# A change to a kernel

A Trainium2 kernel in Tile. Each change is traced through the code before it is run; then its result is given, and at the end why.

## The inputs

From the reference program:

~~~python
D_MODEL = 1024
BATCH = 1
SEQ = 512
DEPTH = 1
N_HEADS = 16
HEAD_DIM = 64
N_KV = 4
GROUP = N_HEADS // N_KV
ROPE_DIM = HEAD_DIM // 4
ROPE_THETA = 500000.0
CMP_BLOCK = 32
CMP_STRIDE = 16
CMP_HIDDEN = 4 * HEAD_DIM
SEL_BLOCK = 64
SEL_TOPK = 16
WINDOW = 512
Q_BLOCK = 128
CONV_DIM = D_MODEL
CONV_WIDTH = 31
D_FF = ((8 * D_MODEL // 3 + 255) // 256) * 256
EPS = 1e-6
kernel_name = "hybrid_nsa_conformer_gated_block"
SPLIT_SIZES = [N_HEADS * HEAD_DIM] + [N_KV * HEAD_DIM] * 6 + [3 * N_HEADS, CONV_DIM, CONV_DIM, D_MODEL, D_MODEL]
IN_COLS = sum(SPLIT_SIZES)
_first_inputs = setup_inputs
_narrow_inputs = setup_inputs
~~~

The reference program's inputs, by name, type and shape:

~~~text
x: float32 [1, 512, 1024]
positions: int32 [1, 512]
norm_mix_g: float32 [1024]
w_in: float32 [1024, 6704]
cmp_k_pos: float32 [32, 64]
cmp_k_w1: float32 [2048, 256]
cmp_k_w2: float32 [256, 64]
cmp_v_pos: float32 [32, 64]
cmp_v_w1: float32 [2048, 256]
cmp_v_w2: float32 [256, 64]
conv_w: float32 [31, 1, 1024]
conv_b: float32 [1024]
conv_norm_g: float32 [1024]
conv_norm_b: float32 [1024]
w_conv_out: float32 [1024, 1024]
b_conv_out: float32 [1024]
w_out: float32 [1024, 1024]
norm_ffn_g: float32 [1024]
w_ffn_gate: float32 [1024, 2816]
w_ffn_up: float32 [1024, 2816]
w_ffn_down: float32 [2816, 1024]
norm_final_g: float32 [1024]
~~~

## The kernel

This version passes the check below.

~~~python
import math
from contextlib import ExitStack
import concourse.bass as bass
import concourse.tile as tile
from concourse import mybir
from concourse._compat import with_exitstack
from concourse.masks import make_identity
F32 = mybir.dt.float32
F32R = mybir.dt.float32r
BF = mybir.dt.bfloat16
I32 = mybir.dt.int32
AF = mybir.ActivationFunctionType
OP = mybir.AluOpType
AX = mybir.AxisListType
PSUM = bass.MemoryType.PSUM
D = 1024
S = 512
KT = D // 128
NT = S // 128
DFF = 2816
FT = DFF // 128
TAPS = 31
NCMP = 32
THETA = 500000.0
EPS = 1e-6
NEG = -1e30
TWO_PI = 2.0 * math.pi
C_Q, C_KC, C_VC, C_KS, C_VS, C_KW, C_VW = 0, 1024, 1280, 1536, 1792, 2048, 2304
C_GN, C_UA, C_UB, C_GA, C_GC = 2560, 2608, 3632, 4656, 5680
@with_exitstack
def hybrid_block(
    ctx: ExitStack,
    tc: tile.TileContext,
    x, positions, norm_mix_g, w_in,
    cmp_k_pos, cmp_k_w1, cmp_k_w2, cmp_v_pos, cmp_v_w1, cmp_v_w2,
    conv_w, conv_b, conv_norm_g, conv_norm_b, w_conv_out, b_conv_out,
    w_out, norm_ffn_g, w_ffn_gate, w_ffn_up, w_ffn_down, norm_final_g,
    out,
):
    nc = tc.nc
    x2 = x.rearrange("b s d -> (b s) d")
    o2 = out.rearrange("b s d -> (b s) d")
    cp = ctx.enter_context(tc.tile_pool(name="const", bufs=1))
    wp = ctx.enter_context(tc.tile_pool(name="weights", bufs=6))
    rp = ctx.enter_context(tc.tile_pool(name="res", bufs=2, side="right"))
    apstack = ExitStack()
    ap = apstack.enter_context(tc.tile_pool(name="acts", bufs=16, side="right"))
    psum_a = ExitStack()
    ps = psum_a.enter_context(tc.tile_pool(name="ps", bufs=1, space=PSUM))
    bstack = ExitStack()
    bp = bstack.enter_context(tc.tile_pool(name="mid", bufs=8))
    kp = bstack.enter_context(tc.tile_pool(name="keys", bufs=4))
    astack = ExitStack()
    pa = astack.enter_context(tc.tile_pool(name="att", bufs=1))
    def acts(name, dt=F32):
        return ap.tile([128, S], dt, name=name, tag="A")
    def mid(name, tag="Z"):
        return bp.tile([128, 544 if tag == "Z" else S], F32, name=name, tag=tag)
    phase = {"early": True, "n": 0, "lo_dve": False, "fine": False}
    def dense(name):
        tag = "dense"
        if phase["early"] and phase["lo_dve"]:
            phase["n"] += 1
            tag = ("sc", "dense")[phase["n"] % 2]
        return ps.tile([128, 512], F32, name=name, tag=tag, bufs=2 if tag == "dense" else 3)
    def scp(name):
        return ps.tile([128, 512], F32, name=name, tag="sc", bufs=3)
    def trp(name):
        return ps.tile([128, 512], F32, name=name, tag="tr", bufs=2)
    idn = cp.tile([128, 128], F32, name="idn")
    make_identity(nc, idn)
    idb = cp.tile([128, 128], BF, name="idb")
    nc.vector.tensor_copy(idb, idn)
    ones = cp.tile([128, 128], F32, name="ones")
    nc.vector.memset(ones, 1.0 / D)
    half = cp.tile([128, 4], F32, name="half")
    nc.vector.memset(half, -0.5)
    epsc = cp.tile([128, 1], F32, name="epsc")
    nc.vector.memset(epsc, EPS)
    def rstd_of(ss, n):
        r = cp.tile([128, n], F32, name="rstd", tag="rstd", bufs=4)
        nc.vector.tensor_scalar(r, ss, 1.0 / D, EPS, op0=OP.mult, op1=OP.add)
        nc.gpsimd.tensor_tensor(r, r, half[:, :n], op=OP.pow)
        return r
    warm = cp.tile([128, 1], F32, name="warm")
    nc.scalar.activation(warm, epsc, AF.Square)
    hs = [pa.tile([128, 1056], F32, name=f"x{t}", tag="S4", bufs=4) for t in range(NT)]
    def load_x(t):
        nc.sync.dma_start(hs[t][:, :D], x2[t * 128:(t + 1) * 128, :])
    WG = 2
    def wload_raw(src, k0, nk, c0, ncol):
        pieces = []
        for a in range(0, nk, WG):
            n = min(WG, nk - a)
            raw = wp.tile([128, WG, 256], F32, name="wr", tag="wr", bufs=6)
            r0 = (k0 + a) * 128
            nc.sync.dma_start(raw[:, :n, :ncol],
                              src[r0:r0 + n * 128, c0:c0 + ncol].rearrange("(k p) n -> p k n", p=128))
            pieces.append((raw, n))
        return pieces
    def wload(src, k0, nk, c0, ncol, pieces=None, on_dve=None, tile=None):
        on_dve = phase["lo_dve"] if on_dve is None else on_dve
        eng = nc.vector if on_dve else nc.gpsimd
        tile = tile or (lambda name: wp.tile([128, WG, 256], F32R, name=name, tag=name))
        res = []
        for raw, n in pieces or wload_raw(src, k0, nk, c0, ncol):
            hi, lo = tile("wh"), tile("wl")
            st = n if phase["early"] else min(n, 2)
            for a in range(0, n, st):
                sl = slice(a, min(a + st, n))
                nc.scalar.copy(hi[:, sl, :ncol], raw[:, sl, :ncol])
                eng.tensor_sub(lo[:, sl, :ncol], raw[:, sl, :ncol], hi[:, sl, :ncol].bitcast(F32))
            res += [(hi[:, j, :], lo[:, j, :]) for j in range(n)]
        return res
    def wload_wide(src, k, c0, ncol=512):
        wide = [wp.tile([128, WG, 256], dt, name=n, tag=n, bufs=6 if n == "wr" else None)
                .rearrange("p a b -> p (a b)") for n, dt in (("wr", F32), ("wh", F32R), ("wl", F32R))]
        raw, hi, lo = (w[:, :ncol] for w in wide)
        nc.sync.dma_start(raw, src[k * 128:(k + 1) * 128, c0:c0 + ncol])
        nc.scalar.copy(hi, raw)
        (nc.vector if phase["lo_dve"] else nc.gpsimd).tensor_sub(lo, raw, hi.bitcast(F32))
        return hi, lo
    load_x(0)
    load_x(1)
    raw0 = [wload_raw(w_in, 4 * kh, 4, C_UB, 256) for kh in range(2)]
    load_x(2)
    load_x(3)
    vst = pa.tile([48, 128], F32, name="vst", tag="pt", bufs=5)
    vecs = [norm_mix_g, conv_b, conv_norm_g, conv_norm_b, b_conv_out, norm_ffn_g]
    for i, v in enumerate(vecs):
        nc.scalar.dma_start(vst[8 * i:8 * i + 8, :], v.rearrange("(a p) -> a p", p=128))
    pv0 = trp("tvec")
    nc.tensor.transpose(pv0[:, :48], vst, idn[:48, :48])
    vec = cp.tile([128, 6, 8], F32, name="vec")
    nc.vector.tensor_copy(vec.rearrange("p a b -> p (a b)"), pv0[:, :48])
    g_mix, cb, lng, lnb, bco, g_ffn = (vec[:, i, :] for i in range(6))
    hT_hi = [acts(f"hThi{k}", F32R) for k in range(KT)]
    hT_lo = [acts(f"hTlo{k}", F32R) for k in range(KT)]
    ws0 = []
    def norm_x(ts):
        rs = []
        for t in ts:
            ss = cp.tile([128, 1], F32, name="ss", tag="ss", bufs=4)
            sq = pa.tile([128, D], BF, name="xsq", tag="pt", bufs=5)
            nc.scalar.activation(sq, hs[t][:, :D], AF.Square, accum_out=ss)
            rs.append(rstd_of(ss, 1))
        for j in range(2):
            for t, r in zip(ts, rs):
                h = hs[t][:, 512 * j:512 * j + 512]
                last = nc.vector.tensor_scalar(h, h, r, None, op0=OP.mult)
        return last.ins
    for th in range(2):
        if th == 0:
            scaled = norm_x((0, 1))
        else:
            with tc.issue_after(evac.ins):
                norm_x((2, 3))
        hsl = slice(256 * th, 256 * th + 256)
        for k in range(KT):
            p = trp("hT")
            for j in range(2):
                nc.tensor.transpose(p[:, j * 128:(j + 1) * 128], hs[2 * th + j][:, k * 128:(k + 1) * 128], idn)
            ev = nc.scalar.activation(hT_hi[k][:, hsl], p[:, :256], AF.Copy, scale=g_mix[:, k:k + 1])
            if k == 1:
                evac = ev
            nc.vector.scalar_tensor_tensor(hT_lo[k][:, hsl], p[:, :256], g_mix[:, k:k + 1],
                                           hT_hi[k][:, hsl].bitcast(F32), op0=OP.mult, op1=OP.subtract)
            if th == 0 and k in (1, 4):
                with tc.issue_after(scaled):
                    ws0.append(wload(None, 0, 4, 0, 256, pieces=raw0[len(ws0)], on_dve=True))
    pst = cp.tile([4, 128], I32, name="pst")
    nc.sync.dma_start(pst, positions.rearrange("b (a p) -> (b a) p", p=128))
    cst = pa.tile([124, 2, 128], F32, name="cst", tag="pt", bufs=5)
    nc.sync.dma_start(
        cst, conv_w.rearrange("j o (a p) -> (j o a) p", p=128).rearrange("(u r) p -> r u p", r=124))
    def mm3(o, lh, ll, rh, rl, first, last):
        nc.tensor.matmul(o, lh, rh, start=first, stop=False, skip_group_check=True)
        nc.tensor.matmul(o, lh, rl, start=False, stop=False, skip_group_check=True)
        nc.tensor.matmul(o, ll, rh, start=False, stop=last, skip_group_check=True)
    def chan_g(src, c0, act_hi, act_lo, evac, ncol=256, halves=((0, S),), ws=None):
        nm_ = (ncol + 127) // 128
        given, ws = ws, ws or []
        def part(p, m, kh, kk, n0=0, n1=S):
            wh, wl = ws[kh][kk]
            w = min(128, ncol - 128 * m)
            sl = slice(128 * m, 128 * m + w)
            k = 4 * kh + kk
            mm3(p[:w, n0:n1], wh[:, sl], wl[:, sl], act_hi[k][:, n0:n1], act_lo[k][:, n0:n1],
                k == 0, k == KT - 1)
        fine = phase["fine"]
        if fine:
            ws.append(wload(src, 0, 4, c0, ncol))
            yield 0
        p = [dense("pch") for _ in range(nm_)]
        for n0, n1 in halves:
            for kh in range(2):
                if not fine and not given and n0 == 0:
                    ws.append(wload(src, 4 * kh, 4, c0, ncol))
                for m in range(nm_):
                    if fine and m == 0 and kh == 0:
                        ws.append(wload(src, 4, 4, c0, ncol))
                    for kk in range(4):
                        part(p[m], m, kh, kk, n0, n1)
                        if fine and kk < 3:
                            yield 640
                    if kh and n1 == S:
                        evac(m, p[m])
                    if fine:
                        yield 640
                if not fine:
                    yield 0
    def tok_g(src, c0, act_hi, act_lo, evac, tts=(0, 1, 2, 3)):
        nu = len(tts) // 2
        ws = []
        def part(p, u, kh, j, kk):
            wh, wl = ws[kh][kk]
            t = tts[2 * u + j]
            sl = slice(128 * t, 128 * t + 128)
            k = 4 * kh + kk
            mm3(p[:, 256 * j:256 * j + 256], act_hi[k][:, sl], act_lo[k][:, sl], wh, wl,
                k == 0 and j == 0, k == KT - 1)
        fine = phase["fine"]
        if fine:
            ws.append(wload(src, 0, 4, c0, 256))
            yield 0
        p = [dense("ptk") for _ in range(nu)]
        for kh in range(2):
            if not fine:
                ws.append(wload(src, 4 * kh, 4, c0, 256))
            elif kh == 0:
                ws.append(wload(src, 4, 4, c0, 256))
            for u in range(nu):
                for j in range(2):
                    for kk in range(4):
                        part(p[u], u, kh, j, kk)
                        if fine and kk % 2 and (kk, j) != (3, 1):
                            yield 640
                if kh:
                    evac(tts[2 * u], p[u].rearrange("p (j c) -> p j c", j=2))
                if fine:
                    yield 640
            if not fine:
                yield 0
    def chan(*a, **k):
        for _ in chan_g(*a, **k):
            pass
    def tok(*a, **k):
        for _ in tok_g(*a, **k):
            pass
    pc0 = trp("tcw")
    for u in range(2):
        nc.tensor.transpose(pc0[:, u * 124:(u + 1) * 124], cst[:, u, :], idn[:124, :124])
    cw = cp.tile([128, TAPS, 8], F32, name="cw")
    nc.vector.tensor_scalar(cw.rearrange("p a b -> p (a b)"), pc0[:, :248], 0.5, None, op0=OP.mult)
    psf = cp.tile([4, 128], F32, name="psf")
    nc.vector.tensor_copy(psf, pst)
    pp0 = trp("tpos")
    nc.tensor.transpose(pp0[:, :4], psf, idn[:4, :4])
    post = cp.tile([128, NT], F32, name="post")
    nc.vector.tensor_copy(post, pp0[:, :4])
    inv = cp.tile([128, 8], F32, name="inv")
    for i in range(8):
        nc.vector.memset(inv[:, i:i + 1], float(THETA ** (-(2.0 * i) / 16.0)))
    ang = cp.tile([128, NT, 8], F32, name="ang")
    nc.vector.tensor_tensor(ang, post[:, :, None].to_broadcast([128, NT, 8]),
                            inv[:, None, :].to_broadcast([128, NT, 8]), op=OP.mult)
    MAGIC = 12582912.0
    kq = cp.tile([128, NT, 8], F32, name="kq")
    nc.vector.tensor_scalar(kq, ang, 1.0 / TWO_PI, None, op0=OP.mult)
    nc.vector.tensor_scalar(kq, kq, MAGIC, None, op0=OP.add)
    nc.vector.tensor_scalar(kq, kq, MAGIC, None, op0=OP.subtract)
    rest = TWO_PI
    for bits in (7, 15, 24, None):
        if bits is None:
            part = rest
        else:
            q = 2.0 ** (bits - 3)
            part = math.floor(rest * q) / q if bits < 24 else math.floor(rest * 2.0 ** 23) / 2.0 ** 23
        rest -= part
        nc.vector.scalar_tensor_tensor(ang, kq, -part, ang, op0=OP.mult, op1=OP.add)
    nc.vector.tensor_scalar(ang, ang, 3.1415925, -3.1415925, op0=OP.min, op1=OP.max)
    mdiag = cp.tile([128, 288], BF, name="mdiag")
    nc.gpsimd.memset(mdiag, 0.0)
    for b in range(2):
        v = mdiag[:, 160 * b:160 * b + 128]
        nc.gpsimd.affine_select(out=v, in_=v, pattern=[[-1, 128]], compare_op=OP.is_ge, fill=NEG,
                                base=0, channel_multiplier=1)
    mcmp = []
    for i in range(NT):
        m = mdiag[:, 128:160] if i == 0 else cp.tile([128, NCMP], BF, name=f"mcmp{i}")
        if i:
            nc.gpsimd.memset(m, 0.0)
        nc.gpsimd.affine_select(out=m, in_=m, pattern=[[-16, NCMP]], compare_op=OP.is_ge, fill=NEG,
                                base=128 * i - 31, channel_multiplier=1)
        mcmp.append(m)
    valid = cp.tile([128, 1], F32, name="valid")
    nc.gpsimd.memset(valid, 1.0)
    nc.gpsimd.affine_select(out=valid, in_=valid, pattern=[[0, 1]], compare_op=OP.is_ge, fill=0.0,
                            base=-31, channel_multiplier=1)
    zs = [mid("z") for _ in range(8)]
    z_done = [None]
    def ub_g(c, **kw):
        def ev(m, p):
            z = zs[2 * c + m]
            nc.vector.memset(z[:, 0:TAPS - 1], 0.0)
            z_done[0] = nc.scalar.activation(z[:, TAPS - 1:TAPS - 1 + S], p, AF.Tanh, scale=0.5).ins
        return chan_g(w_in, C_UB + 256 * c, hT_hi, hT_lo, ev, **kw)
    def ua_g(c):
        def ev(m, p):
            z = zs[2 * c + m][:, TAPS - 1:TAPS - 1 + S]
            nc.vector.scalar_tensor_tensor(z, z, 1.0, p, op0=OP.add, op1=OP.mult)
        return chan_g(w_in, C_UA + 256 * c, hT_hi, hT_lo, ev)
    def run_all(*gens):
        gens = list(gens)
        while gens:
            for g_ in list(gens):
                if next(g_, gens) is gens:
                    gens.remove(g_)
    run_all(ub_g(0, halves=((0, 256), (256, S)), ws=ws0))
    sn = cp.tile([128, NT, 8], F32, name="sn")
    cs = cp.tile([128, NT, 8], F32, name="cs")
    with tc.issue_after(z_done[0]):
        nc.scalar.activation(sn, ang, AF.Sin)
        nc.scalar.activation(cs, ang, AF.Sin, scale=0.5)
    nc.vector.tensor_mul(cs, cs, cs)
    nc.vector.tensor_scalar(cs, cs, -2.0, 1.0, op0=OP.mult, op1=OP.add)
    cos2 = cp.tile([128, NT, 2, 8], F32, name="cos2")
    nc.vector.tensor_copy(cos2, cs[:, :, None, :].to_broadcast([128, NT, 2, 8]))
    nsn = cp.tile([128, NT, 8], F32, name="nsn")
    nc.vector.tensor_scalar(nsn, sn, -1.0, None, op0=OP.mult)
    rope = (cos2.rearrange("p t a b -> p t (a b)"), nsn, sn)
    run_all(ua_g(0))
    for c in range(1, 3):
        run_all(ub_g(c))
        run_all(ua_g(c))
    gate = cp.tile([128, NT, 48], F32, name="gate")
    def rope_rows(p, u, nh, dst):
        c2, ns, sp = rope
        pv = p.rearrange("p j (h d) -> p j h d", d=64)
        tb = lambda a, n: a[:, u:u + 2, None, :].to_broadcast([128, 2, nh, n])
        A = pa.tile([128, 2, nh, 16], F32, name="ropeA", tag="ropeA", bufs=1)
        B = pa.tile([128, 2, nh, 16], F32, name="ropeB", tag="ropeB", bufs=1)
        nc.vector.tensor_tensor(A, pv[:, :, :, 0:16], tb(c2, 16), op=OP.mult)
        nc.vector.tensor_tensor(B[:, :, :, 0:8], pv[:, :, :, 8:16], tb(ns, 8), op=OP.mult)
        nc.vector.tensor_tensor(B[:, :, :, 8:16], pv[:, :, :, 0:8], tb(sp, 8), op=OP.mult)
        dst(A, B)
    ktile = [kp.tile([128, 1056], F32R, name=f"kst{g}", tag="K") for g in range(4)]
    def key_blk(j, b):
        o = 544 + 128 * j if b else 128 * (3 - j)
        return slice(o, o + 128)
    def roped_tokens(c0, evT):
        tiles = []
        def ev(u, p):
            kd = pa.tile([128, 2, 4, 64], F32, name="kd", tag="pt", bufs=5)
            nc.scalar.copy(kd[:, :, :, 16:64], p.rearrange("p j (h d) -> p j h d", d=64)[:, :, :, 16:64])
            def dst(A, B):
                nc.vector.tensor_add(kd[:, :, :, 0:16], A, B)
            rope_rows(p, u, 4, dst)
            tiles.append(kd)
        yield from tok_g(w_in, c0, hT_hi, hT_lo, ev)
        for gp in range(2):
            q = trp("tk")
            for t in range(NT):
                src = tiles[t // 2][:, t % 2, 2 * gp:2 * gp + 2, :].rearrange("p g d -> p (g d)")
                nc.tensor.transpose(q[:, 128 * t:128 * t + 128], src, idn)
            evT(gp, q)
    def cmp_raw(c0, roped):
        raw = [pa.tile([128, S], F32, name="kcraw", tag="q", bufs=8) for _ in range(2)]
        def evT(gp, q):
            for gg in range(2):
                v = q[64 * gg:64 * gg + 64, :].rearrange("p (u a) -> p a u", a=2)
                for a in range(2):
                    nc.scalar.copy(raw[gp][64 * a:64 * a + 64, 256 * gg:256 * gg + 256], v[:, a, :])
        if roped:
            run_all(roped_tokens(c0, evT))
            return raw
        tiles = []
        def ev(u, p):
            kd = pa.tile([128, 2, 4, 64], F32, name="kd", tag="pt", bufs=5)
            nc.scalar.copy(kd.rearrange("p j h d -> p j (h d)"), p)
            tiles.append(kd)
        tok(w_in, c0, hT_hi, hT_lo, ev)
        for gp in range(2):
            q = trp("tv")
            for t in range(NT):
                src = tiles[t // 2][:, t % 2, 2 * gp:2 * gp + 2, :].rearrange("p g d -> p (g d)")
                nc.tensor.transpose(q[:, 128 * t:128 * t + 128], src, idn)
            evT(gp, q)
        return raw
    def cmp_prep(raw, pos, w2):
        pstg = pa.tile([16, 128], F32, name="pstg", tag="pstg", bufs=1)
        nc.scalar.dma_start(pstg, pos.rearrange("(j a) d -> j (a d)", a=2))
        pp = trp("tposc")
        nc.tensor.transpose(pp[:, :16], pstg, idn[:16, :16])
        pt = pa.tile([128, 16], F32, name="cpos", tag="cpos", bufs=1)
        nc.vector.tensor_copy(pt, pp[:, :16])
        w2t = pa.tile([128, 2, 64], F32, name="w2t", tag="w2t", bufs=1)
        nc.scalar.dma_start(w2t, w2.rearrange("(k p) n -> p k n", p=128))
        parts = []
        for ab in range(2):
            tmp = rp.tile([128, 1024], F32, name="kctmp", tag="qd")
            hi = pa.tile([128, 1056], F32R, name="kchi", tag="S4", bufs=4)
            lo = pa.tile([128, 1056], F32R, name="kclo", tag="S4", bufs=4)
            for gp in range(2):
                nc.vector.tensor_tensor(tmp[:, 512 * gp:512 * gp + 512].rearrange("p (n j) -> p n j", j=8),
                                        raw[gp].rearrange("p (n j) -> p n j", j=8),
                                        pt[:, None, 8 * ab:8 * ab + 8].to_broadcast([128, 64, 8]), op=OP.add)
            nc.scalar.copy(hi[:, :1024], tmp)
            nc.vector.tensor_sub(lo[:, :1024], tmp, hi[:, :1024].bitcast(F32))
            if ab:
                nc.vector.memset(hi[:, 1024:1032].bitcast(F32), 0.0)
                nc.vector.memset(lo[:, 1024:1032].bitcast(F32), 0.0)
            parts.append((hi, lo))
        return parts, w2t
    def cmp_mlp(prep, w1, res):
        parts, w2t = prep
        hp = ps.tile([128, 512], F32, name="phid", tag="pv", bufs=1)
        for ab in range(2):
            hi, lo = parts[ab]
            for q4 in range(2):
                ws = wload(w1, 8 * ab + 4 * q4, 4, 0, 256)
                for kk in range(4):
                    j = 4 * q4 + kk
                    o = j + 8 * ab
                    mm3(hp[:, :256], hi[:, o:o + 1017:8], lo[:, o:o + 1017:8], *ws[kk],
                        ab == 0 and j == 0, ab == 1 and j == 7)
                yield
        hid = pa.tile([128, 256], F32, name="hid", tag="pt", bufs=5)
        nc.scalar.activation(hid, hp[:, :256], AF.Silu)
        res.extend((hid, w2t))
    def hid_T(hid):
        tp = trp("thid")
        for kk in range(2):
            nc.tensor.transpose(tp[:, 128 * kk:128 * kk + 128], hid[:, 128 * kk:128 * kk + 128], idn)
        return tp
    def fin_k(hid, w2t):
        tp = hid_T(hid)
        hT = pa.tile([128, 2, 128], F32, name="hTk", tag="pt", bufs=5)
        nc.vector.tensor_copy(hT.rearrange("p a b -> p (a b)"), tp[:, :256])
        o = trp("pkc")
        for kk in range(2):
            nc.tensor.matmul(o[:64, :128], w2t[:, kk, :], hT[:, kk, :], start=(kk == 0), stop=(kk == 1))
        for g in range(4):
            sl = slice(32 * g, 32 * g + 32)
            nc.scalar.copy(ktile[g][0:64, 512:544], o[:64, sl])
            nc.vector.tensor_sub(ktile[g][64:128, 512:544], o[:64, sl], ktile[g][0:64, 512:544].bitcast(F32))
    vcmp = pa.tile([128, 4, 128], F32R, name="vcmp")
    nc.gpsimd.memset(vcmp.bitcast(F32), 0.0)
    def fin_v(hid, w2t):
        tp = hid_T(hid)
        hT = pa.tile([128, 2, 4, 2, 32], F32, name="hTv", tag="pt", bufs=5)
        tv = tp[:, :256].rearrange("p (k g n) -> p k g n", k=2, g=4)
        for kk in range(2):
            nc.vector.tensor_copy(hT[:, kk], tv[:, kk, :, None, :].to_broadcast([128, 4, 2, 32]))
        o = trp("pvc")
        for g in range(4):
            for kk in range(2):
                nc.tensor.matmul(o[:64, 64 * g:64 * g + 64], hT[:, kk, g].rearrange("p a n -> p (a n)"),
                                 w2t[:, kk, :], start=(kk == 0), stop=(kk == 1))
        ov = o[:64, :256].rearrange("p (g d) -> p g d", d=64)
        nc.scalar.copy(vcmp[0:64, :, 0:64], ov)
        nc.vector.tensor_sub(vcmp[0:64, :, 64:128], ov, vcmp[0:64, :, 0:64].bitcast(F32))
    def keys(c0, b):
        def evT(gp, q):
            for gg in range(2):
                r = slice(64 * gg, 64 * gg + 64)
                r2 = slice(64 - 64 * gg, 128 - 64 * gg)
                K = ktile[2 * gp + gg]
                if b:
                    nc.scalar.copy(K[r, 544:1056], q[r, :])
                    nc.vector.tensor_sub(K[r2, 544:1056], q[r, :], K[r, 544:1056].bitcast(F32))
                else:
                    for j in range(NT):
                        js = slice(128 * j, 128 * j + 128)
                        kb = key_blk(j, 0)
                        nc.scalar.copy(K[r, kb], q[r, js])
                        nc.vector.tensor_sub(K[r2, kb], q[r, js], K[r, kb].bitcast(F32))
        return roped_tokens(c0, evT)
    def values(c0, b):
        vt = pa.tile([128, NT, 4, 2, 64], F32R, name=f"v{b}")
        def ev(u, p):
            for j in range(p.shape[1]):
                pj = p[:, j, :].rearrange("p (g d) -> p g d", d=64)
                nc.scalar.copy(vt[:, u + j, :, 0, :], pj)
                nc.vector.tensor_sub(vt[:, u + j, :, 1, :], pj, vt[:, u + j, :, 0, :].bitcast(F32))
        vals.append(vt)
        if not b:
            return tok_g(w_in, c0, hT_hi, hT_lo, ev)
        return values_gates(ev)
    def values_gates(ev):
        n = 304
        p = [dense("pvg"), dense("pvg"), ps.tile([128, 512], F32, name="pvg", tag="pv", bufs=1), trp("pvg")]
        ws = []
        def part(t, k):
            sl = slice(128 * t, 128 * t + 128)
            mm3(p[t][:, :n], hT_hi[k][:, sl], hT_lo[k][:, sl], *ws[k], k == 0, k == KT - 1)
        for k in range(4):
            ws.append(wload_wide(w_in, k, C_VW, n))
            for t in range(NT):
                part(t, k)
        yield
        for k in range(4, KT):
            ws.append(wload_wide(w_in, k, C_VW, n))
        for t in range(NT):
            for k in range(4, KT):
                part(t, k)
            ev(t, p[t][:, None, 0:256])
            nc.scalar.activation(gate[:, t, :], p[t][:, 256:n], AF.Tanh, scale=0.5)
        nc.vector.tensor_scalar(gate, gate, 0.5, 0.5, op0=OP.mult, op1=OP.add)
        nc.vector.tensor_scalar(gate[:, 0, 0:16], gate[:, 0, 0:16], valid, None, op0=OP.mult)
        yield
    def query_dense(g, qd):
        def ev(u, p):
            d = rp.tile([128, 2, 4, 2, 64], F32, name="qd", tag="qd")
            pv = p.rearrange("p j (h d) -> p j h d", d=64)
            for j in range(2):
                nc.scalar.activation(d[:, j, :, :, 0:64],
                                     pv[:, j, :, None, 0:64].to_broadcast([128, 4, 2, 64]), AF.Copy,
                                     scale=0.125)
            def dst(A, B, eng=nc.vector):
                for j in range(2):
                    eng.tensor_tensor(d[:, j, :, :, 0:16], A[:, j, :, None, :].to_broadcast([128, 4, 2, 16]),
                                      B[:, j, :, None, :].to_broadcast([128, 4, 2, 16]), op=OP.add)
            c2, ns, sp = rope
            tb = lambda a_, n: a_[:, u:u + 2, None, :].to_broadcast([128, 2, 4, n])
            A = pa.tile([128, 2, 4, 16], F32, name="ropeA", tag="ropeA", bufs=1)
            B = pa.tile([128, 2, 4, 16], F32, name="ropeB", tag="ropeB", bufs=1)
            src = d[:, :, :, 0, :]
            nc.gpsimd.tensor_tensor(A, src[:, :, :, 0:16], tb(c2, 16), op=OP.mult)
            nc.gpsimd.tensor_tensor(B[:, :, :, 0:8], src[:, :, :, 8:16], tb(ns, 8), op=OP.mult)
            nc.gpsimd.tensor_tensor(B[:, :, :, 8:16], src[:, :, :, 0:8], tb(sp, 8), op=OP.mult)
            dst(A, B, nc.gpsimd)
            qd.append(d)
        return tok_g(w_in, C_Q + 256 * g, hT_hi, hT_lo, ev)
    def query_split(qd, pr):
        res = []
        for h in (2 * pr, 2 * pr + 1):
            t4 = trp("tq")
            for t in range(NT):
                nc.tensor.transpose(t4[:, 128 * t:128 * t + 128],
                                    qd[t // 2][:, t % 2, h].rearrange("p a d -> p (a d)"), idn)
            hi = pa.tile([128, S], F32R, name="qhi", tag="q", bufs=8)
            lo = pa.tile([128, S], F32R, name="qlo", tag="q", bufs=8)
            nc.scalar.copy(hi, t4)
            nc.vector.tensor_sub(lo, t4, hi.bitcast(F32))
            res.append((hi, lo))
        return res
    raw_k = cmp_raw(C_KC, True)
    raw_v = cmp_raw(C_VC, False)
    vals = []
    run_all(keys(C_KS, 0))
    prep_k = cmp_prep(raw_k, cmp_k_pos, cmp_k_w2)
    run_all(keys(C_KW, 1))
    hid_k, hid_v = [], []
    mk = cmp_mlp(prep_k, cmp_k_w1, hid_k)
    run_all(mk, values(C_VS, 0))
    prep_v = cmp_prep(raw_v, cmp_v_pos, cmp_v_w2)
    run_all(values(C_VW, 1))
    fin_k(*hid_k)
    qds = {0: []}
    mv = cmp_mlp(prep_v, cmp_v_w1, hid_v)
    run_all(mv, query_dense(0, qds[0]))
    pcs = []
    for j in range(2):
        t_ = pa.tile([128, 256], F32R, name=f"pc{j}")
        nc.gpsimd.memset(t_.bitcast(F32), 0.0)
        pcs.append(t_)
    cnt = [0]
    def unit(g, qs, i, m, pr):
        tsl = slice(128 * i, 128 * i + 128)
        Dn = cp.tile([128, 3, 2], F32, name="Dn", tag="Dn", bufs=3)
        Ps = []
        dg = mdiag[:, 0:128]
        s0, w1 = 128 * (3 - i), 544 + 128 * (i + 1)
        sblk, wblk = key_blk(i, 0), key_blk(i, 1)
        if i == 0:
            banks = [(384, 672, [(384, 672, mdiag)], [(1, 384, 512), (0, 512, 544), (2, 544, 672)])]
        elif i < 3:
            banks = [(s0, 544, [(sblk.start, sblk.stop, dg), (512, 544, mcmp[i])], [(1, s0, 512), (0, 512, 544)]),
                     (544, w1, [(wblk.start, wblk.stop, dg)], [(2, 544, w1)])]
        else:
            banks = [(0, 512, [(0, 128, dg)], [(1, 0, 512)]),
                     (544, 1056, [(wblk.start, wblk.stop, dg)], [(2, 544, 1056)]),
                     (512, 544, [(512, 544, mcmp[i])], [(0, 512, 544)])]
        for hh in range(2):
            qh, ql = qs[hh]
            K = ktile[g]
            nm = cp.tile([128, 3], F32, name="nm", tag="nm", bufs=4)
            P = pa.tile([128, 1056], F32, name="P", tag="S4", bufs=4)
            for (a, e, masks, branches) in banks:
                sc = scp("sc")
                nc.tensor.matmul(sc[:, :e - a], qh[:, tsl], K[:, a:e], start=True, stop=False)
                nc.tensor.matmul(sc[:, :e - a], ql[:, tsl], K[:, a:e], start=False, stop=False)
                for mi, (ma_, me, mt) in enumerate(masks):
                    nc.tensor.matmul(sc[:, ma_ - a:me - a], idb, mt, start=False, stop=(mi == len(masks) - 1))
                for (b, ba, be) in branches:
                    nc.vector.tensor_reduce(out=nm[:, b:b + 1], in_=sc[:, ba - a:be - a], axis=AX.X, op=OP.max,
                                            negate=True)
                for (b, ba, be) in branches:
                    nc.scalar.activation(P[:, ba:be], sc[:, ba - a:be - a], AF.Exp, bias=nm[:, b:b + 1],
                                         accum_out=Dn[:, b, hh:hh + 1])
                if (a, e) == banks[-1][:2]:
                    Ps.append(P)
                if (hh, a, e) != (1,) + banks[-1][:2]:
                    yield
        R = cp.tile([128, 3, 2], F32, name="R", tag="R", bufs=3)
        nc.vector.reciprocal(R.rearrange("p a b -> p (a b)"), Dn.rearrange("p a b -> p (a b)"))
        h0 = 4 * g + 2 * pr
        gv = gate[:, i, :].rearrange("p (b h) -> p b h", b=3)[:, :, h0:h0 + 2]
        nc.vector.tensor_mul(R, R, gv)
        for hh in range(2):
            P = Ps[hh]
            for (b, ba, be) in ((1, s0, 512), (2, 544, w1), (0, 512, 544)):
                if b:
                    nc.scalar.activation(P[:, ba:be], P[:, ba:be], AF.Copy, scale=R[:, b, hh:hh + 1])
                else:
                    nc.vector.tensor_scalar(P[:, ba:be], P[:, ba:be], R[:, b, hh:hh + 1], None, op0=OP.mult)
        yield "scored"
        pv = ps.tile([128, 256], F32, name="pv", tag="pv", bufs=1)
        def spread(j):
            t4 = trp("tP")
            for b in range(2):
                for hh in range(2):
                    nc.tensor.transpose(t4[:, 256 * b + 128 * hh:256 * b + 128 * hh + 128], Ps[hh][:, key_blk(j, b)], idn)
            ph = pa.tile([128, S], F32R, name="pth", tag="pt", bufs=5)
            pl = pa.tile([128, S], F32R, name="ptl", tag="pt", bufs=5)
            nc.scalar.copy(ph, t4)
            nc.vector.tensor_sub(pl, t4, ph.bitcast(F32))
            return ph, pl
        def spread_c():
            t4 = trp("tPc")
            for hh in range(2):
                nc.tensor.transpose(t4[:32, 128 * hh:128 * hh + 128], Ps[hh][:, 512:544], idn)
            pc = pcs[cnt[0] % 2]
            cnt[0] += 1
            nc.scalar.copy(pc[0:32, :], t4[:32, :256])
            nc.vector.tensor_sub(pc[32:64, :], t4[:32, :256], pc[0:32, :].bitcast(F32))
            return pc
        pp = spread(0)
        yield
        for j in range(i + 1):
            ph, pl = pp
            pp = spread(j + 1) if j < i else spread_c()
            for b in range(2):
                lh = vals[b][:, j, g].rearrange("p a d -> p (a d)")
                nc.tensor.matmul(pv, lh, ph[:, 256 * b:256 * b + 256], start=(j == 0 and b == 0), stop=False)
                nc.tensor.matmul(pv, lh, pl[:, 256 * b:256 * b + 256], start=False, stop=False)
            yield
        pc = pp
        nc.tensor.matmul(pv, vcmp[:, g, :], pc, start=False, stop=True)
        att = pa.tile([128, 128], F32, name="att", tag="att", bufs=2)
        tmp = pa.tile([64, 256], F32, name="pvt", tag="pvt", bufs=1)
        nc.scalar.copy(tmp, pv[64:128, :])
        for hh in range(2):
            nc.vector.tensor_add(att[64 * hh:64 * hh + 64, :], pv[0:64, 128 * hh:128 * hh + 128],
                                 tmp[:, 128 * hh:128 * hh + 128])
        if 8 * g + 4 * pr + i >= 16:
            nc.vector.scalar_tensor_tensor(m[:, tsl], m[:, tsl], 1.0, att, op0=OP.add, op1=OP.mult)
        else:
            nc.gpsimd.tensor_mul(m[:, tsl], m[:, tsl], att)
            nc.gpsimd.tensor_add(m[:, tsl], m[:, tsl], att)
    def tanh_tiles(c0, dst):
        def ev(m, p):
            nc.scalar.activation(dst[m], p, AF.Tanh, scale=0.5)
        return chan_g(w_in, c0, hT_hi, hT_lo, ev)
    cts = [None] * 8
    def conv_pair(c0, step=TAPS):
        for c in (c0, c0 + 1):
            cts[c] = mid(f"ct{c}", "C")
        acc = [scp("cacc") for _ in range(2)] if c0 < 6 else cts[6:8]
        for j in range(TAPS):
            if j and j % step == 0:
                yield
            for c in (c0, c0 + 1):
                z, a = zs[c], acc[c - c0]
                if j == 0:
                    nc.scalar.activation(a, z[:, 0:S], AF.Identity, scale=cw[:, 0, c:c + 1], bias=cb[:, c:c + 1])
                else:
                    nc.vector.scalar_tensor_tensor(cts[c] if j == TAPS - 1 else a, z[:, j:j + S], cw[:, j, c:c + 1],
                                                   a, op0=OP.mult, op1=OP.add)
    norm = {}
    stages = [14, 16, 17, 20, 21]
    def conv_norm(stage):
        cc = [c[:, :S] for c in cts]
        if stage == 0:
            acc = pa.tile([128, S], F32, name="acc", tag="acc", bufs=1)
            nc.gpsimd.tensor_add(acc, cc[0], cc[1])
            for c in range(2, 8):
                nc.gpsimd.tensor_add(acc, acc, cc[c])
            norm["sum"] = acc
        elif stage == 1:
            p = trp("pstat")
            nc.tensor.matmul(p, ones, norm["sum"], start=True, stop=True)
            mean = pa.tile([128, S], F32, name="mean", tag="acc", bufs=1)
            nc.scalar.copy(mean, p)
            for c in range(8):
                nc.vector.tensor_sub(cc[c], cc[c], mean)
        elif stage == 2:
            acc = pa.tile([128, S], F32, name="acc2", tag="acc", bufs=1)
            nc.scalar.activation(acc, cc[0], AF.Square)
            for c in range(1, 8):
                sq = pa.tile([128, S], F32, name="sq", tag="pt", bufs=5)
                nc.scalar.activation(sq, cc[c], AF.Square)
                nc.gpsimd.tensor_add(acc, acc, sq)
            norm["sum"] = acc
        elif stage == 3:
            p = trp("pvar")
            nc.tensor.matmul(p, ones, norm["sum"], start=True, stop=True)
            rs = pa.tile([128, S], F32, name="rs", tag="acc", bufs=1)
            nc.scalar.activation(rs, p, AF.Sqrt, bias=epsc)
            nc.vector.reciprocal(rs, rs)
            norm["rs"] = rs
        elif stage == 4:
            for c in range(8):
                nc.vector.tensor_mul(cc[c], cc[c], norm["rs"])
            for c in range(8):
                nc.scalar.activation(cc[c], cc[c], AF.Silu, scale=lng[:, c:c + 1], bias=lnb[:, c:c + 1])
    ma, gcs = [], []
    phase["early"] = False
    def gc_g(dst):
        n = len(gcs)
        gcs.extend(dst)
        def ev(m, p):
            nc.scalar.activation(dst[m], p, AF.Tanh, scale=0.5)
            nc.scalar.activation(dst[m], dst[m], AF.Copy, bias=1.0)
        return chan_g(w_in, C_GC + 128 * n, hT_hi, hT_lo, ev)
    def gc_key():
        kt_ = kp.tile([128, 1056], F32, name="gc", tag="K")
        return gc_g([kt_[:, 0:512], kt_[:, 512:1024]])
    def ga_g(g):
        gts[g] = [mid("gt") for _ in range(2)]
        return tanh_tiles(C_GA + 256 * g, [t_[:, :S] for t_ in gts[g]])
    y_hi, y_lo = [], []
    def y_split():
        for c in range(8):
            cc = cts[c][:, :S]
            hi, lo = acts(f"yh{c}", F32R), acts(f"yl{c}", F32R)
            nc.scalar.copy(hi, cc)
            nc.vector.tensor_sub(lo, cc, hi.bitcast(F32))
            y_hi.append(hi)
            y_lo.append(lo)
    def conv_out_g(c):
        def ev(m, p):
            ch = 2 * c + m
            cv = cts[ch][:, :S]
            nc.vector.scalar_tensor_tensor(cv, p, bco[:, ch:ch + 1], gcs[ch], op0=OP.add, op1=OP.mult)
        return chan_g(w_conv_out, 256 * c, y_hi, y_lo, ev)
    m_hi, m_lo = [None] * 8, [None] * 8
    def merge(ch, halves=(0, 1)):
        if m_hi[ch] is None:
            m_hi[ch], m_lo[ch] = acts(f"mhi{ch}", F32R), acts(f"mlo{ch}", F32R)
        sl = slice(256 * halves[0], 256 * halves[-1] + 256)
        cv = cts[ch][:, sl]
        nc.vector.tensor_add(cv, cv, ma[ch][:, sl])
        nc.scalar.copy(m_hi[ch][:, sl], cv)
        nc.vector.tensor_sub(m_lo[ch][:, sl], cv, m_hi[ch][:, sl].bitcast(F32))
    x1 = [None] * NT
    def load_x1(t, pool, tag):
        x1[t] = pool.tile([128, D], F32, name=f"x1_{t}", tag=tag, bufs=2)
        nc.sync.dma_start(x1[t], x2[t * 128:(t + 1) * 128, :])
    def w_out_g(th, c):
        fine = phase["fine"]
        ws = [wload_wide(w_out, k, 512 * c) for k in range(4)]
        yield 0
        p = [dense("ptk") for _ in range(2)]
        for kh in range(2):
            if kh == 0:
                ws += [wload_wide(w_out, k, 512 * c) for k in range(4, KT)]
            for j in range(2):
                t = 2 * th + j
                sl = slice(128 * t, 128 * t + 128)
                for kk in range(4):
                    k = 4 * kh + kk
                    mm3(p[j], m_hi[k][:, sl], m_lo[k][:, sl], *ws[k], k == 0, k == KT - 1)
                    if fine and (kk, kh) != (3, 1):
                        yield 640
                if kh:
                    xs = x1[t][:, 512 * c:512 * c + 512]
                    nc.vector.scalar_tensor_tensor(xs, p[j], 0.5, xs, op0=OP.mult, op1=OP.add)
                    if fine:
                        yield 640
    gts = {}
    run_all(conv_pair(0))
    run_all(ga_g(0))
    qs = {(0, 0): query_split(qds[0], 0)}
    fin_v(*hid_v)
    qs[0, 1] = query_split(qds[0], 1)
    run_all(conv_pair(2), conv_pair(4))
    last_conv = None
    work = []
    debt = [0.0]
    def fill(ns):
        debt[0] += ns
        while work and debt[0] > 0:
            c = next(work[0], None)
            if c is None:
                work.pop(0)
            elif c:
                debt[0] -= c
    def fill_until(gen):
        while gen in work:
            c = next(work[0], None)
            if c is None:
                work.pop(0)
            elif c:
                debt[0] -= c
    def mixed(a, na, b, nb):
        steps = [((2 * k + 1) * nb, a) for k in range(na)] + [((2 * k + 1) * na, b) for k in range(nb)]
        return [g_ for _, g_ in sorted(steps, key=lambda s: s[0])]
    phase["fine"] = True
    pend = iter(())
    need = []
    for n in range(32):
        g, pr, i = n // 8, n // 4 % 2, n % 4
        if n % 8 == 0:
            for g_ in need:
                fill_until(g_)
            if g < 3:
                qds[g + 1] = []
                need = [query_dense(g + 1, qds[g + 1]), ga_g(g + 1)]
                work += ([ub_g(3), ua_g(3)] if g == 0 else []) + need
            if g == 0:
                gx = bp.tile([128, 1024], F32, name="gx", tag="gx", bufs=1)
                work.append(gc_g([gx[:, 0:512], gx[:, 512:1024]]))
            else:
                work.append(gc_key())
            if g:
                qs[g, 0] = query_split(qds[g], 0)
        if i == 0:
            ma.append(gts[g][pr])
        cur = unit(g, qs[g, pr], i, ma[-1], pr)
        na, nc_ = (2, 4, 4, 6)[i], ((n - 1) % 4 + 3 if n else 0)
        f = 520 if n < 24 else 800
        for gen in mixed(cur, na, pend, nc_):
            next(gen, None)
            fill(f)
        pend = cur
        if n == 24:
            fill_until(work[-1] if work else None)
            y_split()
            work += [conv_out_g(c) for c in range(4)]
        if n == 25:
            qs[3, 1] = query_split(qds[3], 1)
            for t in range(2):
                load_x1(t, rp, "qd")
        elif g and n % 8 == 1:
            qs[g, 1] = query_split(qds[g], 1)
        if n == 29:
            while work:
                fill_until(work[-1])
            for ch in range(7):
                merge(ch)
        if n == 30:
            merge(7, (0,))
            phase["lo_dve"] = True
            work += [w_out_g(0, c) for c in range(2)]
        if n >= 6:
            if n == 6:
                last_conv = conv_pair(6, 4)
            next(last_conv, None)
        if n in stages:
            conv_norm(stages.index(n))
    for _ in pend:
        fill(800)
    while work:
        fill_until(work[-1])
    phase["fine"] = False
    merge(7, (1,))
    astack.close()
    bstack.close()
    phase["lo_dve"] = True
    phase["early"] = True
    hp = ctx.enter_context(tc.tile_pool(name="hid", bufs=16))
    for t in range(2, NT):
        load_x1(t, hp, "x1")
    h2_hi = [hp.tile([128, S], F32R, name=f"h2hi{k}", tag="H") for k in range(KT)]
    h2_lo = [hp.tile([128, S], F32R, name=f"h2lo{k}", tag="H") for k in range(KT)]
    def h2_norm(th, hh):
        for t, h in zip((2 * th, 2 * th + 1), hh):
            ss = cp.tile([128, 1], F32, name="ss", tag="ss", bufs=4)
            nc.scalar.activation(h, x1[t], AF.Square, accum_out=ss)
            r = rstd_of(ss, 1)
            nc.vector.tensor_scalar(h, x1[t], r, None, op0=OP.mult)
    def h2_T(th, hh):
        for k in range(KT):
            p = trp("th2")
            for j in range(2):
                nc.tensor.transpose(p[:, 128 * j:128 * j + 128], hh[j][:, 128 * k:128 * k + 128], idn)
            sl = slice(256 * th, 256 * th + 256)
            nc.scalar.activation(h2_hi[k][:, sl], p[:, :256], AF.Copy, scale=g_ffn[:, k:k + 1])
            nc.vector.scalar_tensor_tensor(h2_lo[k][:, sl], p[:, :256], g_ffn[:, k:k + 1],
                                           h2_hi[k][:, sl].bitcast(F32), op0=OP.mult, op1=OP.subtract)
    hh = [hp.tile([128, D], F32, name="h2", tag="h2", bufs=2) for j in range(2)]
    h2_norm(0, hh)
    run_all(w_out_g(1, 0))
    h2_T(0, hh)
    run_all(w_out_g(1, 1))
    apstack.close()
    fp = ctx.enter_context(tc.tile_pool(name="ffn", bufs=1))
    a_hi = [fp.tile([128, S], F32R, name=f"ahi{f}") for f in range(FT)]
    a_lo = [fp.tile([128, S], F32R, name=f"alo{f}") for f in range(FT)]
    hh = [hp.tile([128, D], F32, name="h2", tag="h2", bufs=2) for j in range(2)]
    h2_norm(1, hh)
    gfin = fp.tile([128, D], F32, name="gfin")
    nc.gpsimd.dma_start(gfin, norm_final_g[None, :].to_broadcast([128, D]))
    def ffn_chunk(c, n0, n1):
        sgs = []
        def ev_g(m, p):
            s_ = fp.tile([128, S], F32, name="sil", tag="sil", bufs=3)
            nc.scalar.activation(s_[:, n0:n1], p[:, n0:n1], AF.Silu)
            sgs.append(s_)
        def ev_u(m, p):
            f = 2 * c + m
            s_ = sgs[m][:, n0:n1]
            nc.vector.tensor_mul(s_, p[:, n0:n1], s_)
            nc.scalar.copy(a_hi[f][:, n0:n1], s_)
            nc.vector.tensor_sub(a_lo[f][:, n0:n1], s_, a_hi[f][:, n0:n1].bitcast(F32))
        for src, ev in ((w_ffn_gate, ev_g), (w_ffn_up, ev_u)):
            p = [dense("pf") for _ in range(2)]
            for kh in range(2):
                ws = wload(src, 4 * kh, 4, 256 * c, 256)
                for m in range(2):
                    for kk in range(4):
                        k = 4 * kh + kk
                        sl = slice(128 * m, 128 * m + 128)
                        mm3(p[m][:, n0:n1], ws[kk][0][:, sl], ws[kk][1][:, sl], h2_hi[k][:, n0:n1], h2_lo[k][:, n0:n1],
                            k == 0, k == KT - 1)
                    if kh:
                        ev(m, p[m])
    ffn_chunk(0, 0, 256)
    h2_T(1, hh)
    ffn_chunk(0, 256, 512)
    for c in range(1, DFF // 256):
        ffn_chunk(c, 0, 512)
    sums = fp.tile([128, NT, 3], F32, name="sums")
    def out_piece(t, j, c0, c1, o):
        xs = x1[t][:, c0:c1]
        nc.vector.tensor_add(xs, o, xs)
        sq = fp.tile([128, 512], BF, name="sqf", tag="sqf", bufs=2)
        nc.scalar.activation(sq[:, :c1 - c0], xs, AF.Square, accum_out=sums[:, t, j:j + 1])
    pd = [dense("pd") for _ in range(NT)]
    for k in range(FT):
        wh, wl = wload_wide(w_ffn_down, k, 0)
        for t in range(NT):
            sl = slice(128 * t, 128 * t + 128)
            mm3(pd[t], a_hi[k][:, sl], a_lo[k][:, sl], wh, wl, k == 0, k == FT - 1)
    for t in range(NT):
        out_piece(t, 0, 0, 512, pd[t])
    pd = [dense("pd") for _ in range(2)]
    for k0 in range(0, FT, 4):
        nk = min(4, FT - k0)
        ws = wload(w_ffn_down, k0, nk, 512, 256)
        for t in range(NT):
            o = pd[t // 2][:, 256 * (t % 2):256 * (t % 2) + 256]
            sl = slice(128 * t, 128 * t + 128)
            for kk in range(nk):
                k = k0 + kk
                mm3(o, a_hi[k][:, sl], a_lo[k][:, sl], *ws[kk],
                    k == 0 and t % 2 == 0, k == FT - 1)
    for t in range(NT):
        out_piece(t, 1, 512, 768, pd[t // 2][:, 256 * (t % 2):256 * (t % 2) + 256])
    nw = 6 * WG
    wk = wload(w_ffn_down, 0, nw, 768, 256)
    for k0 in range(nw, FT, WG):
        wk += wload(w_ffn_down, k0, min(WG, FT - k0), 768, 256, tile=lambda name: hp.tile(
            [128, S], F32R, name=name, tag="H").rearrange("p (k n) -> p k n", k=2))
    s01 = fp.tile([128, NT], F32, name="s01")
    for t in range(NT):
        nc.vector.tensor_tensor(s01[:, t:t + 1], sums[:, t, 0:1], sums[:, t, 1:2], op=OP.add)
        nc.vector.tensor_scalar(s01[:, t:t + 1], s01[:, t:t + 1], 1.0 / D, EPS, op0=OP.mult, op1=OP.add)
        nc.vector.tensor_mul(x1[t][:, 0:768], x1[t][:, 0:768], gfin[:, 0:768])
    for t in range(NT):
        o = dense("pd")[:, :256]
        sl = slice(128 * t, 128 * t + 128)
        for k in range(FT):
            mm3(o, a_hi[k][:, sl], a_lo[k][:, sl], wk[k][0], wk[k][1], k == 0, k == FT - 1)
        out_piece(t, 2, 768, 1024, o)
        r = cp.tile([128, 1], F32, name="rstd", tag="rstd", bufs=4)
        nc.vector.tensor_scalar(r, sums[:, t, 2:3], 1.0 / D, s01[:, t:t + 1], op0=OP.mult, op1=OP.add)
        nc.gpsimd.tensor_tensor(r, r, half[:, :1], op=OP.pow)
        xt, rows = x1[t], slice(t * 128, (t + 1) * 128)
        nc.vector.tensor_scalar(xt[:, 0:512], xt[:, 0:512], r, None, op0=OP.mult)
        nc.sync.dma_start(o2[rows, 0:512], xt[:, 0:512])
        nc.scalar.activation(xt[:, 512:768], xt[:, 512:768], AF.Copy, scale=r)
        nc.vector.scalar_tensor_tensor(xt[:, 768:1024], xt[:, 768:1024], r, gfin[:, 768:1024],
                                       op0=OP.mult, op1=OP.mult)
        nc.sync.dma_start(o2[rows, 512:1024], xt[:, 512:1024])
    psum_a.close()
_INS = ['x', 'positions', 'norm_mix_g', 'w_in', 'cmp_k_pos', 'cmp_k_w1', 'cmp_k_w2', 'cmp_v_pos', 'cmp_v_w1',
        'cmp_v_w2', 'conv_w', 'conv_b', 'conv_norm_g', 'conv_norm_b', 'w_conv_out', 'b_conv_out', 'w_out',
        'norm_ffn_g', 'w_ffn_gate', 'w_ffn_up', 'w_ffn_down', 'norm_final_g']
_OUTS = [((1, 512, 1024), 'float32')]
def kernel(**inputs):
    import numpy as _np
    import concourse.bacc as _bacc
    from concourse.bass_utils import run_bass_kernel_spmd as _run
    nc = _bacc.Bacc("TRN2", target_bir_lowering=False, num_devices=1)
    arrays, args = {}, []
    for name in _INS:
        a = _np.ascontiguousarray(_np.asarray(inputs[name]))
        arrays[f"in_{name}_dram"] = a
        args.append(nc.dram_tensor(f"in_{name}_dram", a.shape, mybir.dt.from_np(a.dtype), kind="ExternalInput").ap())
    for i, (shape, dtype) in enumerate(_OUTS):
        dt = mybir.dt.from_np(_np.dtype(dtype))
        args.append(nc.dram_tensor(f"out_{i}_dram", shape, dt, kind="ExternalOutput").ap())
    with tile.TileContext(nc) as tc:
        hybrid_block(tc, *args)
    r = _run(nc, [arrays], core_ids=[0])
    return r.results[0]["out_0_dram"]
~~~

## The check

Each version is built for the chip and then run in the instruction-level simulator with its race detector on. The run must end, and the outputs must be finite and agree with the reference within bounds. A version can fail by a data race, a semaphore race, a deadlock, NaN or inf, wrong values, a read of memory that it has not written, or a refusal by the build. The simulator fills memory that was never written with NaN and refuses most reads of bytes that still belong to an earlier tile. Tile gives a tile its slot at its first write; tiles of one tag take their slots in the order in which the code first writes them, while other ready work may be reordered; a deadlock over slots is found when the kernel is built.

## Change 1, to the kernel above

~~~diff
--- before.py
+++ after.py
@@ -1,3 +1,4 @@
+import itertools
 import math
 from contextlib import ExitStack
 import concourse.bass as bass
@@ -62,9 +63,9 @@
         if phase["early"] and phase["lo_dve"]:
             phase["n"] += 1
             tag = ("sc", "dense")[phase["n"] % 2]
-        return ps.tile([128, 512], F32, name=name, tag=tag, bufs=2 if tag == "dense" else 3)
+        return ps.tile([128, 512], F32, name=name, tag=tag, bufs=2)
     def scp(name):
-        return ps.tile([128, 512], F32, name=name, tag="sc", bufs=3)
+        return ps.tile([128, 512], F32, name=name, tag="sc", bufs=2)
     def trp(name):
         return ps.tile([128, 512], F32, name=name, tag="tr", bufs=2)
     idn = cp.tile([128, 128], F32, name="idn")
@@ -664,22 +665,22 @@
             nc.scalar.activation(dst[m], p, AF.Tanh, scale=0.5)
         return chan_g(w_in, c0, hT_hi, hT_lo, ev)
     cts = [None] * 8
-    def conv_pair(c0, step=TAPS):
-        for c in (c0, c0 + 1):
+    def conv_taps(chans):
+        acc = {}
+        for k, c in enumerate(chans):
             cts[c] = mid(f"ct{c}", "C")
-        acc = [scp("cacc") for _ in range(2)] if c0 < 6 else cts[6:8]
+            acc[c] = ps.tile([128, 512], F32, name="cacc", tag="cv", bufs=1) if k == 0 else scp("cacc")
         for j in range(TAPS):
-            if j and j % step == 0:
-                yield
-            for c in (c0, c0 + 1):
-                z, a = zs[c], acc[c - c0]
+            for c in chans:
+                z, a = zs[c], acc[c]
                 if j == 0:
                     nc.scalar.activation(a, z[:, 0:S], AF.Identity, scale=cw[:, 0, c:c + 1], bias=cb[:, c:c + 1])
                 else:
                     nc.vector.scalar_tensor_tensor(cts[c] if j == TAPS - 1 else a, z[:, j:j + S], cw[:, j, c:c + 1],
                                                    a, op0=OP.mult, op1=OP.add)
+                yield 0
     norm = {}
-    stages = [14, 16, 17, 20, 21]
+    stages = [16, 17, 18, 20, 21]
     def conv_norm(stage):
         cc = [c[:, :S] for c in cts]
         if stage == 0:
@@ -780,13 +781,13 @@
                     if fine:
                         yield 640
     gts = {}
-    run_all(conv_pair(0))
+    run_all(conv_taps((0, 1)))
     run_all(ga_g(0))
     qs = {(0, 0): query_split(qds[0], 0)}
     fin_v(*hid_v)
     qs[0, 1] = query_split(qds[0], 1)
-    run_all(conv_pair(2), conv_pair(4))
-    last_conv = None
+    run_all(conv_taps((2, 3)))
+    taps = itertools.chain(*(conv_taps((c,)) for c in range(4, 8)))
     work = []
     debt = [0.0]
     def fill(ns):
@@ -833,6 +834,7 @@
         f = 520 if n < 24 else 800
         for gen in mixed(cur, na, pend, nc_):
             next(gen, None)
+            next(taps, None)
             fill(f)
         pend = cur
         if n == 24:
@@ -854,11 +856,9 @@
             merge(7, (0,))
             phase["lo_dve"] = True
             work += [w_out_g(0, c) for c in range(2)]
-        if n >= 6:
-            if n == 6:
-                last_conv = conv_pair(6, 4)
-            next(last_conv, None)
         if n in stages:
+            for _ in taps:
+                pass
             conv_norm(stages.index(n))
     for _ in pend:
         fill(800)
~~~

### Trace

1. The diff, hunk by hunk.
- `import itertools`: a module name.
- `dense` and `scp`: PSUM tag "sc" goes from 3 bufs to 2.
- `conv_pair` becomes `conv_taps(chans)`: the first channel accumulates in new PSUM tag "cv" (bufs=1), any second one in "sc"; it yields after every tap. Channels 6 and 7 formerly accumulated in `cts`.
- `stages` becomes [16, 17, 18, 20, 21].
- Before the loop: channels 0,1, then later 2,3, are run to the end; channels 4..7 become a lazy chain `taps`.
- In the `mixed` loop: one `next(taps, None)` per step.
- The `last_conv` block is removed; `taps` is drained before each `conv_norm`.

2. PSUM space. The tags of `ps` are "dense" 2, "sc" 2, "tr" 2, "pv" 1, "cv" 1. Each tile is at most 128 x 512 fp32, one 2 KiB bank, so the sum is 8. The Trainium skill's PSUM page gives 8 banks per partition. The old sum was 2+3+2+1 = 8. It fits exactly.

3. Does any place hold three "sc" tiles at once? In `unit`, each `sc` gets its matmuls, its `tensor_reduce` and its `AF.Exp` before the `yield`, so none lives across a pause; the next first write waits only for reads earlier in the code. `conv_taps((0, 1))` and `((2, 3))` hold one "sc" each and are drained by `run_all` before `unit` begins. The chained calls have one channel, so `k == 0` and no "sc" at all.

4. The tail uses "sc" through `dense` when `early and lo_dve`. `pd = [dense("pd") for _ in range(NT)]` takes four consecutive values of `phase["n"]`, hence two "sc" and two "dense" whatever the parity. Both have 2 bufs. The two following `pd` tiles, one per tag, are written after `out_piece` has been written for the four. The `ffn_chunk` pairs take one of each. No order is cyclic.

5. The "cv" slot has one buffer: is it handed over while still needed? Channel 0 ends at j=30, where `cts[c] if j == TAPS - 1 else a` writes SBUF and reads `a` for the last time. Channel 2 first writes "cv" after that in code order; channel 4 after channel 2; `itertools.chain` starts channel 5 only after channel 4 is exhausted. Each first write waits on a finished reader that comes earlier in code.

6. Operand legality. The j=0 activation reads SBUF and writes fp32 PSUM on ScalarE. The taps read `z` from SBUF and `a` from PSUM, one PSUM tensor input, and write fp32. The PSUM page permits one PSUM tensor input for VectorE and 4-byte writes. Each accumulator has its own bank, so no bank is shared with a matmul of another tile; the ScalarE to VectorE order on `a` is a tracked dependence.

7. Are `zs[6]` and `zs[7]` written in code before channel 6 reads them? They come from `ub_g(3)`, `ua_g(3)`, put into `work` at n=0. Steps per n are na + nc_:
- n=0: 2+0 = 2; n=1: 4+3 = 7; n=2: 4+4 = 8; n=3: 6+5 = 11.
- n=4: 2+6 = 8; n=5: 7; n=6: 8; n=7: 11.
The sum is 62. Each channel yields 31 times, so channels 4 and 5 use exactly steps 1..62, and tap j=30 of channel 5 is the last step of n=7. Call 63 resumes past the yield of channel 5, finishes it, and starts channel 6 in n=8.

8. At the top of n=8, before `mixed`, `for g_ in need: fill_until(g_)` runs, with `need` = `query_dense(1)`, `ga_g(1)`. `work` was `[ub_g(3), ua_g(3), query_dense, ga_g, gc_g]`, and `fill_until` always advances `work[0]`, so ub and ua are exhausted by then. `zs[6]` and `zs[7]` therefore have their gated values, and their 30 leading zeros, before the first read. The count is fixed by code and not by timing.

9. Tag "Z" has 8 bufs and is shared by `zs` and `gt`. `gt` tiles live until `merge`, so they never free early. First writes: zs0..5 (6 slots), gt of g=0 (2), then zs6,7, then gt of g=1, g=2, g=3.
- zs6,7 need two freed slots: zs0,1, ended by `conv_taps((0, 1))`.
- gt of g=1 need zs2,3, ended by `conv_taps((2, 3))` before the loop.
- gt of g=2 are created at n=8 and written in later `work`; they need zs4,5, whose last tap is in n=7.
- gt of g=3 are created at n=16 and need zs6,7. Steps n=8..11 give 34, n=12..15 give 34, total 130, above 124, so channel 7 ends within n=15.
Each slot's last reader precedes its new writer in code. The new pace closes without a cycle.

10. Does `conv_norm(0)` at n=16 see all eight `cts`? All 124 taps were issued by n=15, and `for _ in taps: pass` would take any rest. "C" has 8 bufs for 8 tiles, each first written at j=30, and none is reused. A later `next(taps, None)` on an exhausted chain returns None.

11. The moved stages. "acc" (bufs=1) still goes acc, mean, acc2, rs in the same order at n=16, 17, 18, 20, each after the previous readers. Stage 2 at n=18 writes seven `sq` in "pt" (5 bufs) while the paused unit holds `ph, pl`; three slots remain, and each `sq` frees after its add. In the loop, "tr" has no tile live across a pause. Stage 4 at n=21 precedes `y_split` at n=24.

12. Values. For each channel the taps, their order and the 0.5 in `cw` are unchanged; only the fp32 accumulator's place differs for 6 and 7. `run_all` accepts a yielded 0, since it tests only for `gens`. No name `last_conv` or `conv_pair` remains.

13. Forecast. No fault was met. The riskiest new access is channel 6's read of `zs[6]` at call 63, closed by `for g_ in need: fill_until(g_)` at the top of n=8; next is the "Z" slot reuse, closed by the counts 62 and 124. The version is expected to pass.

Verdict before the run: it passes the check (chance of passing: 92 in 100).

### Result

The version passed the check. It also gave the right result on a Trainium2 chip.

## Why change 1 passed

A near version read memory that it had not written, or went out of bounds:

~~~text
RuntimeError: Attempt to read data for sbuf tensor ct7_4007 (id: 601) accessed memory that's uninitialized
~~~

From that version to this one:

~~~diff
--- before.py
+++ after.py
@@ -681,5 +681,5 @@
                 yield 0
     norm = {}
-    stages = [14, 16, 17, 20, 21]
+    stages = [16, 17, 18, 20, 21]
     def conv_norm(stage):
         cc = [c[:, :S] for c in cts]
@@ -858,4 +858,6 @@
             work += [w_out_g(0, c) for c in range(2)]
         if n in stages:
+            for _ in taps:
+                pass
             conv_norm(stages.index(n))
     for _ in pend:
~~~

The place most easily broken is `conv_norm(0)`, which reads all eight `cts`. A `cts[c]` tile is first written at the last tap (`cts[c] if j == TAPS - 1 else a`). Channels 4 to 7 now advance one tap per `next(taps, None)`, 124 taps in all.

The step counts per n are fixed in the code: 62 by the end of n=7, 96 by n=11, 104, 111 and 119 by n=12, 13 and 14, and 130 by n=15. Channel 7 occupies calls 94 to 124. With stage 0 at n=14, only 119 calls have been made, so channel 7 stands at j=25 and `ct7` has no bytes yet; the near version's message names exactly `ct7`, uninitialized.

The first entry, 16, of `stages = [16, 17, 18, 20, 21]` puts the read after call 124, which falls within n=15. `for _ in taps: pass` would also finish the chain. At n=16 it finds no tap left, so in this version the stage move alone suffices; the drain with stage 14 was not run.

The rule comes from the code: a generator's writes exist only as far as it has been advanced. The message confirms it.

The trace in hindsight. Step 10, with step 9's totals of 130 against 124, decided it. Step 11 is false in "while the paused unit holds `ph, pl`; three slots remain": at n=18 the current unit has taken 4 steps and stands at `yield "scored"`, before `spread(0)`, and the previous unit, given 4 steps, has ended; no unit holds a "pt" tile and all five slots serve `sq`. Step 12 is false in "only the fp32 accumulator's place differs for 6 and 7": channels 0, 2, 4 and 5 also moved, from tag "sc" to "cv". The result settles the read of `zs[6]` and the slot order of "Z", "sc" and "cv".

To carry over. When work run to completion becomes a generator advanced per loop step, count the steps issued before each consumer against the step at which the generator last writes the consumer's tile, here 119 (stage 0 at n=14) or 138 (at n=16) against 124.
